# A change to a kernel

A Trainium2 kernel in Tile for eight cores. Each change is traced through the code before it is run; then its result is given, and at the end why.

## The inputs

From the reference program:

~~~python
D_MODEL = 1024
BATCH = 1
SEQ = 512
DEPTH = 1
DEC_BATCH = 1
DEC_SEQ = 256
PAST_LEN = 128
N_HEADS = 8
QK_NOPE = 64
QK_ROPE = 32
V_HEAD = 64
Q_LORA = 384
KV_LORA = 256
ATTN_WIDTH = N_HEADS * V_HEAD
ROPE_THETA = 10000.0
Q_BLOCK = 128
ATTN_SCALE = (QK_NOPE + QK_ROPE) ** -0.5
CONV_CH = D_MODEL - ATTN_WIDTH
CONV_K = 31
CONV_PAD = (CONV_K - 1) // 2
IN_WIDTH = Q_LORA + KV_LORA + QK_ROPE + 2 * CONV_CH
MIX_WIDTH = ATTN_WIDTH + CONV_CH
D_FF = -(-8 * D_MODEL // (3 * 256)) * 256
EPS = 1e-6
kernel_name = "hymba_mla_conformer_encoder"
_first_inputs = setup_float32
_narrow_inputs = setup_float32
~~~

The reference program's inputs, by name, type and shape, before any split over the cores:

~~~text
x_prompt: bfloat16 [1, 512, 1024]
x_sample: bfloat16 [1, 256, 1024]
norm1_g: bfloat16 [1, 1024]
w_in: bfloat16 [1, 1024, 1696]
q_norm_g: bfloat16 [1, 384]
w_uq: bfloat16 [1, 384, 768]
kv_norm_g: bfloat16 [1, 256]
w_ukv: bfloat16 [1, 256, 1024]
dw_w: bfloat16 [1, 31, 512]
dw_b: bfloat16 [1, 512]
conv_ln_g: bfloat16 [1, 512]
conv_ln_b: bfloat16 [1, 512]
attn_out_g: bfloat16 [1, 512]
conv_out_g: bfloat16 [1, 512]
w_out: bfloat16 [1, 1024, 1024]
norm2_g: bfloat16 [1, 1024]
w_gate: bfloat16 [1, 1024, 2816]
w_up: bfloat16 [1, 1024, 2816]
w_down: bfloat16 [1, 2816, 1024]
final_g: bfloat16 [1024]
~~~

## The kernel

This version passes the check below.

~~~python
import numpy as np
import concourse.bass as bass
import concourse.tile as tile
from concourse import mybir
from concourse.libnrt import PhysicalAddress, get_dma_mask_from_physical, logical_to_physical_core_id
BF = mybir.dt.bfloat16
FH = mybir.dt.float16
F32 = mybir.dt.float32
ALU = mybir.AluOpType
AF = mybir.ActivationFunctionType
AX = mybir.AxisListType
ET = mybir.EngineType
G8 = [list(range(8))]
ALL = ("core_a", "core_b", "hbm")
D = 1024
EPS = 1e-6
SCALE = float(96 ** -0.5)
TA, TB = 64, 32
NT = TA + TB
TG = 32
NFF = 11
def input_shard_spec():
    return {
        "x_prompt": (None, ALL, None),
        "x_sample": (None, ALL, None),
        "w_uq": (None, None, ALL),
        "w_ukv": (None, None, ALL),
        "dw_w": (None, None, ALL),
        "dw_b": (None, ALL),
        "w_gate": (None, None, "hbm"),
        "w_up": (None, None, "hbm"),
        "w_down": (None, "hbm", None),
    }
def _route(arm, to_rank):
    lg = arm.logical - arm.logical % 8 + to_rank
    ph = logical_to_physical_core_id(lg, arm.node_id_4, trn_type="TRN2")
    pa = PhysicalAddress.from_phys(ph, node_id=arm.node_id_4)
    mask = get_dma_mask_from_physical(int(arm) % 128, ph)
    return dict(pid=pa.pnc, routing_id=pa.rid), mask
def _first_bits(mask, n):
    bits = [i for i in range(16) if mask >> i & 1][:n]
    assert len(bits) == n
    return sum(1 << b for b in bits)
def _tables():
    inv = (1.0 / (np.float32(10000.0) ** (np.arange(0, 32, 2, dtype=np.float32) / np.float32(32)))).astype(np.float32)
    ang = np.arange(512, dtype=np.float32)[:, None] * inv[None, :]
    cos, sin = np.cos(ang).astype(np.float32), np.sin(ang).astype(np.float32)
    c2 = np.concatenate([cos, cos], 1)
    s2 = np.concatenate([-sin, sin], 1)
    q = np.ones((128, 512), np.float32)
    q[64:96], q[96:128] = c2.T, s2.T
    q *= np.float32(SCALE)
    k = np.zeros((8, NT, 64), np.float32)
    for r in range(8):
        k[r, :TA, :32], k[r, :TA, 32:] = c2[64 * r:64 * r + 64], s2[64 * r:64 * r + 64]
        k[r, TA:, :32], k[r, TA:, 32:] = c2[32 * r:32 * r + 32], s2[32 * r:32 * r + 32]
    return q.astype(np.float16), k
def kernel(tc, ins, outs):
    nc = tc.nc
    V, S, P, T = nc.vector, nc.scalar, nc.gpsimd, nc.tensor
    pid = nc.sync.partition_id()
    qtab_np, ktab_np = _tables()
    qtab_d = nc.inline_tensor(qtab_np, name="qtab_d")
    ktab_d = nc.inline_tensor(ktab_np.reshape(8 * NT, 64), name="ktab_d")
    SYNC = mybir.DependencyInfo(mybir.DependencyClass.Sync, mybir.DependencyReason.DATA)
    w_in = ins["w_in"][0]
    with tc.sbuf_pool(name="const", bufs=1) as cp, \
         tc.sbuf_pool(name="work", bufs=2) as wp, \
         tc.psum_pool(name="ps", bufs=1) as pp, \
         tc.manual_schedule(engines={ET.PE, ET.DVE, ET.Activation, ET.SP}):
        turn = [0]
        def ps(name, cols=512, dt=F32, bank=None):
            if bank is None:
                bank, turn[0] = turn[0], (turn[0] + 1) % 8
            return pp.tile([128, cols], dt, name=name, tag=f"b{bank}")
        xs = cp.tile([NT, D], BF, name="xs")
        nc.sync.dma_start(out=xs[0:TA], in_=ins["x_prompt"][0])
        nc.scalar.dma_start(out=xs[TA:NT], in_=ins["x_sample"][0])
        wA = cp.tile([128, 8, 672], BF, name="wA")
        wc = cp.tile([128, 8, 128], BF, name="wc")
        w_in_v = w_in.rearrange("(p k) n -> p k n", k=8)
        g1 = cp.tile([128, 8], BF, name="g1")
        nc.scalar.dma_start(out=g1[:], in_=ins["norm1_g"][0].rearrange("(p k) -> p k", k=8))
        def ld(out, in_):
            return nc.sync.dma_start(out=out, in_=in_)
        gqkv = cp.tile([128, 6], BF, name="gqkv")
        V.memset(gqkv[:], 1.0)
        ktab = cp.tile([NT, 64], F32, name="ktab")
        wuq = cp.tile([128, 3, 96], BF, name="wuq")
        wukv = cp.tile([128, 2, 128], BF, name="wukv")
        dwl = cp.tile([16, 128], BF, name="dwl")
        V.memset(dwl[:], 0.0)
        dww = ins["dw_w"][0]
        for c in range(4):
            ld(wA[:, 2 * c:2 * c + 2, :], w_in_v[:, 2 * c:2 * c + 2, 0:672])
            if c == 1:
                ld(gqkv[:, 0:2], ins["kv_norm_g"][0].rearrange("(p k) -> p k", k=2))
            if c == 2:
                ld(gqkv[:, 3:6], ins["q_norm_g"][0].rearrange("(p k) -> p k", k=3))
        ld(ktab[:], ktab_d[bass.ds(pid * NT, NT), :])
        ld(dwl[0:16, 0:64], dww[0:31:2, :])
        ld(dwl[0:15, 64:128], dww[1:31:2, :])
        ld(wuq[:], ins["w_uq"][0].rearrange("(p k) n -> p k n", k=3))
        ld(wukv[:], ins["w_ukv"][0].rearrange("(p k) n -> p k n", k=2))
        for c in range(2):
            ld(wc[:, :, 64 * c:64 * c + 64], w_in_v[:, :, bass.ds(pid * 64 + (672 + 512 * c), 64)])
        qtab = cp.tile([128, 512], FH, name="qtab")
        ld(qtab[:], qtab_d[:, :])
        lng = cp.tile([128, 4, 4], BF, name="lng")
        for i, n in enumerate(("conv_ln_g", "conv_ln_b", "conv_out_g", "attn_out_g")):
            ld(lng[:, i, :], ins[n][0].rearrange("(p k) -> p k", k=4))
        dwb = cp.tile([128, 64], BF, name="dwb")
        ld(dwb[:], ins["dw_b"][0:1, :].to_broadcast([128, 64]))
        g2 = cp.tile([128, 8], BF, name="g2")
        ld(g2[:], ins["norm2_g"][0].rearrange("(k p) -> p k", k=8))
        xg = cp.tile([128, 3, 256], BF, name="xg")
        for g in range(3):
            src = (ins["x_sample"][0], ins["x_prompt"][0][0:32], ins["x_prompt"][0][32:64])[g]
            ld(xg[:, g, :], src.rearrange("t (h n) -> h t n", h=4))
        actw = cp.tile([128, 4], F32, name="actw")
        V.memset(actw[:], 0.0)
        S.activation(actw[:], actw[:], AF.Exp)
        zz = cp.tile([128, 512], BF, name="zz")
        V.memset(zz[:], 0.0)
        ident = cp.tile([128, 128], BF, name="ident")
        P.memset(ident[:], 0.0)
        P.affine_select(out=ident[:], in_=ident[:], compare_op=ALU.not_equal, fill=1.0, base=0,
                        pattern=[[-1, 128]], channel_multiplier=1)
        negh = cp.tile([128, 4], F32, name="negh")
        V.memset(negh[:], -0.5)
        onesb = cp.tile([128, 1], BF, name="onesb")
        V.memset(onesb[:], 1.0)
        idenh = cp.tile([128, 128], FH, name="idenh")
        V.tensor_copy(idenh[:], ident[:])
        U = cp.tile([128, 544 + 288], BF, name="U")
        P.memset(U[:], 0.0)
        vaug = cp.tile([128, 6, 65], BF, name="vaug")
        P.memset(vaug[:], 1.0)
        krr = cp.tile([NT, 128], FH, name="krr")
        P.memset(krr[:], 0.0)
        def warm(n):
            pw = ps("pw")
            for i in range(n):
                T.matmul(pw[:, 0:512], lhsT=zz[:, 0:128], rhs=zz[:], start=True, stop=True)
        warm(14)
        def rsq(dst, src, scale, n, eps=EPS):
            t = wp.tile([128, 4], F32, name="rsq_t", tag="rsq_t", bufs=4)
            p = dst.shape[0]
            V.tensor_scalar(t[:p, :n], src, scale, eps, op0=ALU.mult, op1=ALU.add)
            return P.tensor_tensor(dst, t[:p, :n], negh[:p, :n], op=ALU.pow)
        junk = cp.tile([128, D], BF, name="junk")
        ssx = cp.tile([NT, 1], F32, name="ssx")
        S.activation(junk[:NT, :], xs[:], AF.Square, accum_out=ssx[:])
        r1 = cp.tile([NT, 1], F32, name="r1")
        rsq(r1[:], ssx[:], 1.0 / D, 1)
        h1 = cp.tile([NT, D], FH, name="h1")
        V.tensor_scalar(h1[:], xs[:], r1[:], None, op0=ALU.mult)
        xT = cp.tile([128, 8, NT], FH, name="xT")
        for h in range(2):
            pt = ps("pt", 1024, FH)
            for k in range(4):
                T.transpose(pt[:, k * NT:(k + 1) * NT], h1[:, bass.ds(4 * h + k, 128, step=8)], idenh[:NT, :NT])
            xT_i = V.tensor_tensor(xT[:, 4 * h:4 * h + 4, :], pt[:, 0:4 * NT].rearrange("p (k t) -> p k t", k=4),
                            g1[:, 4 * h:4 * h + 4].unsqueeze(2).to_broadcast([128, 4, NT]), op=ALU.mult)
        fold = cp.tile([128, 4, 32], F32, name="fold")
        fold1 = cp.tile([128, 32], F32, name="fold1")
        V.tensor_reduce(fold1[:], ident[:].rearrange("p (h t) -> p t h", h=4), axis=AX.X, op=ALU.add)
        V.tensor_copy(fold[:], fold1[:].unsqueeze(1).to_broadcast([128, 4, 32]))
        fold = fold[:].rearrange("p h t -> p (h t)")
        sel = cp.tile([64, 2, 4, 32], F32, name="sel")
        for g in range(2):
            V.tensor_copy(sel[:, g], ident[0:64, 32 * g:32 * g + 32].unsqueeze(1).to_broadcast([64, 4, 32]))
        xall = cp.tile([128, 8, 8, NT], FH, name="xall", tag="big")
        with tc.collective(replica_groups=G8, shared_outs=[xall[:]], sems=1, stream="xg") as cc:
            n1 = cc.remote_dma_broadcast_einops(xall[:], xT[:], remote_sem=cc.sems[0], repeat="R p c t -> S p R c t")
            cc.wait_inc(cc.sems[0], n1, acquire=[xall[:]])
        warm(2)
        pcq = ps("pcq")
        pkv = ps("pkv")
        for k in range(8):
            T.matmul(pkv[:NT, 0:288], lhsT=xT[:, k, :], rhs=wA[:, k, 384:672], start=k == 0, stop=k == 7)
            T.matmul(pcq[:NT, 0:384], lhsT=xT[:, k, :], rhs=wA[:, k, 0:384], start=k == 0, stop=k == 7)
        warm(4)
        pdw = ps("pdw", 1024, BF)
        T.transpose(pdw[:, 0:16], dwl[:], ident[0:16, 0:16])
        warm(2)
        ssq = cp.tile([NT, 2], F32, name="ssq")
        S.activation(junk[:NT, 0:256], pkv[:NT, 0:256], AF.Square, scale=1.0 / 16.0, accum_out=ssq[:, 1:2])
        S.activation(junk[:NT, 256:640], pcq[:NT, 0:384], AF.Square, scale=float(384 ** -0.5), accum_out=ssq[:, 0:1])
        ka = cp.tile([NT, 32], F32, name="ka")
        kb = cp.tile([NT, 32], F32, name="kb")
        V.tensor_tensor(ka[:], pkv[:NT, 256:288], ktab[:, 0:32], op=ALU.mult)
        V.tensor_tensor(kb[:, 0:16], pkv[:NT, 272:288], ktab[:, 32:48], op=ALU.mult)
        V.tensor_tensor(kb[:, 16:32], pkv[:NT, 256:272], ktab[:, 48:64], op=ALU.mult)
        V.tensor_tensor(krr[:, 64:96], ka[:], kb[:], op=ALU.add)
        V.tensor_tensor(krr[:, 96:128], ka[:], kb[:], op=ALU.add)
        scl = cp.tile([NT, 2], F32, name="scl")
        scl_i = rsq(scl[:], ssq[:], 1.0, 2)
        cqs = cp.tile([NT, 384], FH, name="cqs")
        ckvs = cp.tile([NT, 256], FH, name="ckvs")
        V.tensor_scalar(ckvs[:], pkv[:NT, 0:256], scl[:, 1:2], None, op0=ALU.mult)
        S.activation(cqs[:], pcq[:NT, 0:384], AF.Copy, scale=scl[:, 0:1])
        plt = ps("plt", 1024, FH)
        for c in range(2):
            T.transpose(plt[:, c * NT:(c + 1) * NT], ckvs[:, bass.ds(c, 128, step=2)], idenh[:NT, :NT])
        T.transpose(plt[:, 2 * NT:3 * NT], krr[:], idenh[:NT, :NT])
        for c in range(3):
            T.transpose(plt[:, (3 + c) * NT:(4 + c) * NT], cqs[:, bass.ds(c, 128, step=3)], idenh[:NT, :NT])
        warm(4)
        pl6 = plt[:, 0:6 * NT].rearrange("p (k t) -> p k t", k=6)
        mB = cp.tile([128, 6, TB], FH, name="mB")
        mA = cp.tile([128, 6, TA], FH, name="mA")
        V.tensor_tensor(mB[:], pl6[:, :, TA:NT], gqkv[:].unsqueeze(2).to_broadcast([128, 6, TB]), op=ALU.mult)
        mA_i = V.tensor_tensor(mA[:], pl6[:, :, 0:TA], gqkv[:].unsqueeze(2).to_broadcast([128, 6, TA]), op=ALU.mult)
        wq2 = cp.tile([128, 3, 128], BF, name="wq2")
        S.copy(wq2[:, :, 0:96], wuq[:])
        S.copy(wq2[:, :, 96:112], wuq[:, :, 80:96])
        S.copy(wq2[:, :, 112:128], wuq[:, :, 64:80])
        mask = cp.tile([128, 64], F32, name="mask")
        V.tensor_tensor(mask[:], ident[:, 0:64], ident[:, 64:128], op=ALU.add)
        wcol = cp.tile([128, 16], F32, name="wcol")
        V.tensor_scalar(wcol[:], pdw[:, 0:16], 0.5, None, op0=ALU.mult)
        dg = cp.tile([128, 16, 64], BF, name="dg")
        P.tensor_tensor(dg[:], mask[:].unsqueeze(1).to_broadcast([128, 16, 64]), wcol[:].unsqueeze(2).to_broadcast([128, 16, 64]), op=ALU.mult)
        aB = cp.tile([128, 8, 6, TB], FH, name="aB")
        aA = cp.tile([128, 8, 6, TA], FH, name="aA")
        with tc.collective(replica_groups=G8, shared_outs=[aB[:], aA[:]], sems=2, stream="ag") as cc:
            n1 = cc.remote_dma_broadcast_einops(aB[:], mB[:], remote_sem=cc.sems[0], repeat="R p c t -> S p R c t")
            n2 = cc.remote_dma_broadcast_einops(aA[:], mA[:], remote_sem=cc.sems[1], repeat="R p c t -> S p R c t")
            cc.wait_inc(cc.sems[0], n1, acquire=[aB[:]])
            cc.wait_inc(cc.sems[1], n2, acquire=[aA[:]])
        chain = [mA_i.ins.name] * 4
        def late(out, in_):
            d = nc.sync.dma_start(out=out, in_=in_)
            tc.add_manual_dep(d.ins, chain[-4], SYNC, reason="throttle")
            chain.append(d.ins.name)
        wout = cp.tile([128, 8, D], BF, name="wout")
        w_out = ins["w_out"][0]
        for half in (1, 0):
            v = w_out[512 * half:512 * half + 512].rearrange("(p k) n -> p k n", k=4)
            for j in range(4):
                late(wout[:, 4 * half + j:4 * half + j + 1, :], v[:, j:j + 1, :])
        wg = cp.tile([128, 8, NFF * 128], BF, name="wg")
        wu = cp.tile([128, 8, NFF * 128], BF, name="wu")
        wd = cp.tile([128, NFF, D], BF, name="wd")
        gv = ins["w_gate"][0].rearrange("(k p) n -> p k n", k=8)
        uv = ins["w_up"][0].rearrange("(k p) n -> p k n", k=8)
        dv = ins["w_down"][0].rearrange("(i p) n -> p i n", p=128)
        for lo, hi in ((0, 384), (384, 768), (768, 1152), (1152, 1408)):
            for w, v in ((wg, gv), (wu, uv)):
                for k in (0, 4):
                    late(w[:, k:k + 4, lo:hi], v[:, k:k + 4, lo:hi])
        for i in range(NFF):
            late(wd[:, i:i + 1], dv[:, i:i + 1])
        fg = cp.tile([128, 256], BF, name="fg")
        for h in range(4):
            late(fg[h * 32:(h + 1) * 32], ins["final_g"][None, h * 256:(h + 1) * 256].to_broadcast([32, 256]))
        OPS, BANK = {}, {}
        def op(name, eng, dur, deps, fn, lat=0.0, alloc=None, rd=()):
            assert name not in OPS and all(d in OPS for d in deps), name
            OPS[name] = (eng, dur, tuple(deps), fn, lat, alloc, tuple(rd) + ((alloc,) if alloc else ()))
        def ext(name, at):
            op(name, None, at, (), None)
        def dve(n):
            return 0.07 + n * 1.04e-3
        def act(n):
            return 0.14 + n * 0.83e-3
        for name, at in (("xall", 23.2), ("dg", 24.6), ("agB", 25.6), ("agA", 27.8), ("woC", 32.5), ("woA", 35.7),
                         ("w0", 40.5), ("w1", 45.4), ("w2", 50.2), ("w3", 53.6), ("wd", 62.5)):
            ext(name, at)
        SQ = "BA"
        SEQ = ((0, 256, aB, TB, 2), (256, 512, aA, TA, 4))
        GROUPS = ((0,), (1, 2))
        def rsq_op(name, deps, dst, src, scale, n, rd=()):
            op(name, "D", 0.07, deps, lambda: rsq(dst(), src(), scale, n), lat=0.7 + 0.15 * n, rd=rd)
        th = cp.tile([64, 768], F32, name="th")
        ybs = [cp.tile([128, 2, 64], BF, name="ybB"), cp.tile([128, 4, 64], BF, name="ybA")]
        yts = [cp.tile([TB, 8, 64], BF, name="ytB"), cp.tile([TA, 8, 64], BF, name="ytA")]
        kT = cp.tile([128, 768], FH, name="kT")
        qT = cp.tile([128, 768], FH, name="qT")
        ob = cp.tile([128, 6, 64], BF, name="ob")
        ats = [cp.tile([TB, 8, 64], BF, name="atB"), cp.tile([TA, 8, 64], BF, name="atA")]
        lnf = cp.tile([128, 2, 4], F32, name="lnf")
        cog = cp.tile([128, 4], F32, name="cog")
        def lnprep():
            V.tensor_copy(lnf[:], lng[:, 0:2, :])
            V.tensor_scalar(cog[:], lng[:, 2, :], 0.5, None, op0=ALU.mult)
        op("lnprep", "D", 0.14, ["agB"], lnprep)
        def branch(si):
            q = SQ[si]
            off, n, a, tr, nk = SEQ[si]
            base, ts, o6 = (544, 0)[si], (slice(TA, NT), slice(0, TA))[si], off // 128
            tt = (TB, TA)[si]
            def uproj():
                for k in range(8):
                    T.matmul(BANK["pu" + q][:, 0:n], lhsT=wc[:, k, :], rhs=xall[:, :, k, ts], start=k == 0, stop=k == 7)
            op("u" + q, "P", 8 * n / 1950, ["xall"], uproj, alloc="pu" + q)
            op("th" + q, "A", act(n), ["u" + q], lambda: S.activation(th[:, off:off + n], BANK["pu" + q][64:128, 0:n], AF.Tanh, scale=0.5), rd=["pu" + q])
            op("u1" + q, "D", dve(n), ["th" + q], lambda: V.scalar_tensor_tensor(
                U[0:64, base + 15:base + 15 + n], th[:, off:off + n], 1.0, BANK["pu" + q][0:64, 0:n], op0=ALU.add, op1=ALU.mult), rd=["pu" + q])
            op("u2" + q, "D", 0.07 + n * 0.26e-3, ["u1" + q], lambda: V.tensor_copy(
                U[64:128, base + 14:base + 14 + n], U[0:64, base + 15:base + 15 + n]), lat=0.1)
            def conv(i):
                for tap in range(16):
                    T.matmul(BANK["py" + q][:, i * 64:(i + 1) * 64],
                             lhsT=U[:, bass.ds(base + i + 2 * tap, 128, step=nk)], rhs=dg[:, tap, :],
                             start=tap == 0, stop=tap == 15)
            for i in range(nk):
                op(f"cv{q}{i}", "P", 0.56, ["u2" + q, "dg"] + ([f"cv{q}{i - 1}"] if i else []), lambda i=i: conv(i),
                   alloc=None if i else "py" + q, rd=["py" + q] if i else ())
            def yb():
                V.tensor_tensor(ybs[si][:], BANK["py" + q][:, 0:64 * nk].rearrange("p (i c) -> p i c", i=nk),
                                dwb[:].unsqueeze(1).to_broadcast([128, nk, 64]), op=ALU.add)
                with tc.collective(replica_groups=G8, shared_outs=[yts[si][:]], sems=1, stream=f"yt{si}") as cc:
                    n1 = cc.remote_dma_broadcast_einops(yts[si][:], ybs[si][:], remote_sem=cc.sems[0], rearrange="R (S a) i c -> S (a i) R c")
                    cc.wait_inc(cc.sems[0], n1, acquire=[yts[si][:]])
            op("yb" + q, "D", dve(64 * nk), [f"cv{q}{nk - 1}"], yb, lat=2.7, rd=["py" + q])
            def mk():
                for c in range(2):
                    T.matmul(BANK["pk" + q][0:64, 0:n], lhsT=wukv[:, c, 0:64], rhs=a[:, :, c, :], start=c == 0, stop=c == 1)
            def mq_():
                for c in range(3):
                    T.matmul(BANK["pq" + q][:, 0:n], lhsT=wq2[:, c, :], rhs=a[:, :, 3 + c, :], start=c == 0, stop=c == 2)
            def mvv():
                per = 128 // tr
                for r in range(8):
                    b, kt = r % per, r // per
                    for c in range(2):
                        T.matmul(BANK["pv" + q][b * tr:(b + 1) * tr, kt * 64:(kt + 1) * 64], lhsT=a[:, r, c, :], rhs=wukv[:, c, 64:128], start=c == 0, stop=c == 1)
            op("mk" + q, "P", 2 * n / 1950, ["ag" + q], mk, alloc="pk" + q)
            op("mq" + q, "P", 3 * n / 1950, ["ag" + q], mq_, alloc="pq" + q)
            op("mv" + q, "P", 0.6, ["ag" + q], mvv, alloc="pv" + q)
            op("kc" + q, "A", act(n) * 0.9, ["mk" + q], lambda: S.copy(kT[0:64, off:off + n], BANK["pk" + q][0:64, 0:n]), rd=["pk" + q])
            op("kr" + q, "A", act(n), ["ag" + q], lambda: S.copy(kT[64:128, off:off + n].rearrange("p (r t) -> p r t", r=8), a[64:128, :, 2, :]))
            op("qc" + q, "D", dve(n), ["mq" + q], lambda: V.tensor_tensor(qT[:, off:off + n], BANK["pq" + q][:, 0:n], qtab[:, 0:n], op=ALU.mult), rd=["pq" + q])
            op("vc" + q, "D", dve(64 * nk), ["mv" + q], lambda: V.tensor_copy(
                vaug[:, o6:o6 + nk, 0:64], BANK["pv" + q][:, 0:nk * 64].rearrange("p (k d) -> p k d", k=nk)), rd=["pv" + q])
            nm, pr, prT = {}, {}, {}
            def mx(i):
                nm[i] = cp.tile([128, 1], F32, name=f"nm{q}{i}")
                V.tensor_reduce(nm[i][:], BANK[f"sc{q}{i}"][:, 0:n], axis=AX.X, op=ALU.max, negate=True)
            def ex(i):
                pr[i] = cp.tile([128, n], BF, name=f"pr{q}{i}")
                S.activation(pr[i][:], BANK[f"sc{q}{i}"][:, 0:n], AF.Exp, bias=nm[i][:])
            def fl(i):
                for kt in range(nk):
                    T.transpose(BANK[f"pt{q}{i}"][:, kt * 128:(kt + 1) * 128], pr[i][:, kt * 128:(kt + 1) * 128], ident[:])
            def fc(i, eng):
                prT[i] = cp.tile([128, n], BF, name=f"prT{q}{i}")
                (S.copy if eng == "A" else V.tensor_copy)(prT[i][:], BANK[f"pt{q}{i}"][:, 0:n])
            def pv(i):
                for kt in range(nk):
                    T.matmul(BANK["po" + q][:, i * 65:(i + 1) * 65], lhsT=prT[i][:, kt * 128:(kt + 1) * 128], rhs=vaug[:, o6 + kt, :], start=kt == 0, stop=kt == nk - 1)
            def norm():
                rc = cp.tile([128, nk], F32, name="rc" + q)
                p3 = BANK["po" + q][:, 0:nk * 65].rearrange("p (i c) -> p i c", i=nk)
                V.reciprocal(rc[:], p3[:, :, 64])
                V.tensor_tensor(ob[:, o6:o6 + nk, :], p3[:, :, 0:64], rc[:].unsqueeze(2).to_broadcast([128, nk, 64]), op=ALU.mult)
                with tc.collective(replica_groups=G8, shared_outs=[ats[si][:]], sems=1, stream=f"at{si}") as cc:
                    n1 = cc.remote_dma_broadcast_einops(ats[si][:], ob[:, o6:o6 + nk, :], remote_sem=cc.sems[0], rearrange="R (S a) i c -> S (a i) R c")
                    cc.wait_inc(cc.sems[0], n1, acquire=[ats[si][:]])
            for i in range(nk):
                op(f"sc{q}{i}", "P", 0.05 + n / 1950, ["kc" + q, "kr" + q, "qc" + q], lambda i=i: T.matmul(
                    BANK[f"sc{q}{i}"][:, 0:n], lhsT=qT[:, bass.ds(off + i, 128, step=nk)], rhs=kT[:, off:off + n], start=True, stop=True), alloc=f"sc{q}{i}")
                op(f"mx{q}{i}", "D", dve(n), [f"sc{q}{i}"], lambda i=i: mx(i), rd=[f"sc{q}{i}"])
                op(f"ex{q}{i}", "A", act(n), [f"mx{q}{i}"], lambda i=i: ex(i), rd=[f"sc{q}{i}"])
                op(f"fl{q}{i}", "P", nk * 0.075, [f"ex{q}{i}"], lambda i=i: fl(i), alloc=f"pt{q}{i}")
                eng = "D" if i % 2 == 0 else "A"
                op(f"fc{q}{i}", eng, dve(n) * 0.6 if eng == "D" else act(n) * 0.85, [f"fl{q}{i}"], lambda i=i, e=eng: fc(i, e), rd=[f"pt{q}{i}"])
                op(f"pv{q}{i}", "P", nk * 0.045, [f"fc{q}{i}", "vc" + q] + ([f"pv{q}{i - 1}"] if i else []), lambda i=i: pv(i),
                   alloc=None if i else "po" + q, rd=["po" + q] if i else ())
            op("nr" + q, "D", 0.22 + dve(64 * nk), [f"pv{q}{nk - 1}"], norm, lat=2.8, rd=["po" + q])
            ytf = yts[si][:].rearrange("p r c -> p (r c)")
            mv = cp.tile([tt, 2], F32, name="mv" + q)
            rln = cp.tile([tt, 1], F32, name="rln" + q)
            zn = cp.tile([tt, 512], BF, name="zn" + q)
            vv = cp.tile([128, 4, tt], F32, name="vv" + q)
            tv = cp.tile([128, 4, tt], F32, name="tv" + q)
            u2 = cp.tile([128, 4, tt], BF, name="u2" + q)
            sq = cp.tile([128, 4, tt], BF, name="sq" + q)
            u3 = cp.tile([128, 4, tt], BF, name="u3" + q)
            rut = cp.tile([tt, 1], F32, name="rut" + q)
            ng = len(GROUPS[si])
            ruh = cp.tile([128, ng], F32, name="ruh" + q)
            def bn():
                st6 = cp.tile([tt, 6], F32, name="st6" + q)
                V.bn_stats(st6[:], ytf)
                V.bn_aggr(mv[:], st6[:])
                rsq(rln[:], mv[:, 1:2], 1.0, 1)
            def zT():
                for j in range(4):
                    T.transpose(BANK["pz" + q][:, j * tt:(j + 1) * tt], zn[:, bass.ds(j, 128, step=4)], ident[:tt, :tt])
            def vvf():
                V.tensor_tensor(vv[:], BANK["pz" + q][:, 0:4 * tt].rearrange("p (k t) -> p k t", k=4),
                                lnf[:, 0, :].unsqueeze(2).to_broadcast([128, 4, tt]), op=ALU.mult)
                V.tensor_tensor(vv[:], vv[:], lnf[:, 1, :].unsqueeze(2).to_broadcast([128, 4, tt]), op=ALU.add)
            def pss():
                for j in range(4):
                    T.matmul(BANK["ss" + q][0:tt, 0:1], lhsT=sq[:, j, :], rhs=onesb[:], start=j == 0, stop=j == 3)
            def spread(dst, src):
                for m in range(ng):
                    T.matmul(dst[:, m:m + 1], lhsT=sel[0:tt, m].rearrange("p h t -> p (h t)"), rhs=src, start=True, stop=True)
            def proj(bank, lhs, m, w0):
                for j in range(4):
                    for h in range(4):
                        T.matmul(BANK[bank][h * 32:(h + 1) * 32, 0:256], lhsT=lhs[:, j, 32 * m:32 * m + 32],
                                 rhs=wout[:, w0 + j, h * 256:(h + 1) * 256], start=j == 0, stop=j == 3)
            op("bn" + q, "D", 0.95, ["yb" + q, "lnprep"], bn, lat=0.8)
            op("zn" + q, "D", 0.33, ["bn" + q], lambda: V.tensor_scalar(zn[:], ytf, mv[:, 0:1], rln[:], op0=ALU.subtract, op1=ALU.mult))
            op("zT" + q, "P", 0.25, ["zn" + q], zT, alloc="pz" + q)
            op("vv" + q, "D", 2 * dve(4 * tt) + 0.13, ["zT" + q], vvf, rd=["pz" + q])
            op("tv" + q, "A", act(4 * tt), ["vv" + q], lambda: S.activation(tv[:], vv[:], AF.Tanh, scale=0.5))
            op("us" + q, "D", dve(4 * tt), ["tv" + q], lambda: V.scalar_tensor_tensor(u2[:], tv[:], 1.0, vv[:], op0=ALU.add, op1=ALU.mult))
            op("sq" + q, "A", act(4 * tt), ["us" + q], lambda: S.activation(sq[:], u2[:], AF.Square))
            op("u3" + q, "D", dve(4 * tt), ["us" + q], lambda: V.tensor_tensor(
                u3[:], u2[:], cog[:].unsqueeze(2).to_broadcast([128, 4, tt]), op=ALU.mult))
            op("ss" + q, "P", 0.2, ["sq" + q], pss, alloc="ss" + q)
            rsq_op("rut" + q, ["ss" + q], lambda: rut[:], lambda: BANK["ss" + q][0:tt, 0:1], 0.25 / 512, 1, rd=["ss" + q])
            op("sr" + q, "P", 0.15, ["rut" + q], lambda: spread(BANK["sr" + q], rut[:]), alloc="sr" + q)
            op("ruh" + q, "D", 0.07, ["sr" + q], lambda: V.tensor_copy(ruh[:], BANK["sr" + q][:, 0:ng]), rd=["sr" + q])
            xas, x1s_ = [], []
            for m, g in enumerate(GROUPS[si]):
                xa = cp.tile([128, 256], F32, name=f"x1a{g}")
                xas.append(xa)
                op(f"pu{g}", "P", 0.7, ["u3" + q, "woC"], lambda m=m, g=g: proj(f"pu{g}", u3, m, 4), alloc=f"pu{g}")
                op(f"xa{g}", "D", 0.4, [f"pu{g}", "ruh" + q], lambda m=m, g=g, xa=xa: V.scalar_tensor_tensor(
                    xa[:], BANK[f"pu{g}"][:, 0:256], ruh[:, m:m + 1], xg[:, g, :], op0=ALU.mult, op1=ALU.add), rd=[f"pu{g}"])
            at = ats[si][:].rearrange("p r c -> p (r c)")
            ssa = cp.tile([tt, 1], F32, name="ssa" + q)
            aT = cp.tile([128, 4, tt], BF, name="aT" + q)
            ra = cp.tile([128, ng], F32, name="ra" + q)
            ss2 = cp.tile([128, ng], F32, name="ss2" + q)
            r2 = cp.tile([128, ng], F32, name="r2" + q)
            hp = cp.tile([128, 2, ng, 8, 32], BF, name="hp" + q)
            HP.append(hp)
            jk = cp.tile([128, 512], BF, name="jk" + q)
            def patT():
                for j in range(4):
                    T.transpose(BANK["pa" + q][:, j * tt:(j + 1) * tt], at[:, bass.ds(j, 128, step=4)], ident[:tt, :tt])
            op("ssa" + q, "A", act(512) + 0.09, ["nr" + q], lambda: S.activation(jk[:tt, 0:512], at, AF.Square, accum_out=ssa[:]))
            op("paT" + q, "P", 0.25, ["nr" + q], patT, alloc="pa" + q)
            op("aT" + q, "D", dve(4 * tt), ["paT" + q], lambda: V.tensor_tensor(
                aT[:], BANK["pa" + q][:, 0:4 * tt].rearrange("p (k t) -> p k t", k=4),
                lng[:, 3, :].unsqueeze(2).to_broadcast([128, 4, tt]), op=ALU.mult), rd=["pa" + q])
            op("sa" + q, "P", 0.15, ["ssa" + q], lambda: spread(BANK["sa" + q], ssa[:]), alloc="sa" + q)
            rsq_op("ra" + q, ["sa" + q], lambda: ra[:], lambda: BANK["sa" + q][:, 0:ng], 1.0 / 512, ng, rd=["sa" + q])
            for m, g in enumerate(GROUPS[si]):
                x1 = cp.tile([128, 256], F32, name=f"x1{g}")
                x1s_.append(x1)
                X1.append(x1)
                op(f"pm{g}", "P", 0.7, ["aT" + q, "woA"], lambda m=m, g=g: proj(f"pm{g}", aT, m, 0), alloc=f"pm{g}")
                op(f"x1{g}", "D", 0.4, [f"pm{g}", "ra" + q, f"xa{g}"], lambda m=m, g=g: V.scalar_tensor_tensor(
                    x1s_[m][:], BANK[f"pm{g}"][:, 0:256], ra[:, m:m + 1], xas[m][:], op0=ALU.mult, op1=ALU.add), rd=[f"pm{g}"])
                op(f"s2{g}", "A", act(256) + 0.09, [f"x1{g}"], lambda m=m: S.activation(
                    jk[:, 0:256], x1s_[m][:], AF.Square, accum_out=ss2[:, m:m + 1]))
            op("pf" + q, "P", 0.15, [f"s2{g}" for g in GROUPS[si]], lambda: T.matmul(
                BANK["pf" + q][:, 0:ng], lhsT=fold, rhs=ss2[:], start=True, stop=True), alloc="pf" + q)
            rsq_op("r2" + q, ["pf" + q], lambda: r2[:], lambda: BANK["pf" + q][:, 0:ng], 1.0 / D, ng, rd=["pf" + q])
            h2s = []
            def phT(m, g):
                for c in range(2):
                    T.transpose(BANK[f"ph{g}"][:, c * 128:(c + 1) * 128], h2s[m][:, c * 128:(c + 1) * 128], ident[:])
            def hpf(m, g):
                V.tensor_tensor(hp[:, 0, m].rearrange("p (h c) t -> p c h t", h=4),
                                BANK[f"ph{g}"][:, 0:256].rearrange("p (c h t) -> p c h t", c=2, h=4),
                                g2[:].rearrange("p (h c) -> p c h", h=4).unsqueeze(3).to_broadcast([128, 2, 4, 32]), op=ALU.mult)
                if m == ng - 1:
                    with tc.collective(replica_groups=G8, shared_outs=[hp[:, 1]], sems=1, stream=f"hx{si}") as cc:
                        for arm in tc.SwitchCoreId([ET.Pool], n=128):
                            to, mask_ = _route(arm, (arm.logical % 8) ^ 1)
                            cc.remote_dma(hp[:, 1].rearrange("p a k t -> p (a k t)"), hp[:, 0].rearrange("p a k t -> p (a k t)"),
                                          remote_sem=cc.sems[0], dma_engine_mask=_first_bits(mask_, 16), **to)
                        cc.wait_inc(cc.sems[0], 16, acquire=[hp[:, 1]], expected_ns=2000)
            for m, g in enumerate(GROUPS[si]):
                h2 = cp.tile([128, 256], BF, name=f"h2{g}")
                h2s.append(h2)
                op(f"h2{g}", "D", 0.27, ["r2" + q], lambda m=m: V.tensor_scalar(h2s[m][:], x1s_[m][:], r2[:, m:m + 1], None, op0=ALU.mult))
                op(f"ph{g}", "P", 0.2, [f"h2{g}"], lambda m=m, g=g: phT(m, g), alloc=f"ph{g}")
                op(f"hp{g}", "D", 0.34, [f"ph{g}"] + ([f"hp{g - 1}"] if m else []), lambda m=m, g=g: hpf(m, g), lat=2.5 if m == ng - 1 else 0.0, rd=[f"ph{g}"])
            nt = 64 * ng
            hh = cp.tile([128, NFF, 2, ng, 32], BF, name="hh" + q)
            HH.append(hh)
            tg = {}
            def gu(i):
                for w, ww in enumerate((wg, wu)):
                    for k in range(8):
                        T.matmul(BANK[f"gu{q}{i}"][:, w * nt:(w + 1) * nt], lhsT=ww[:, k, i * 128:(i + 1) * 128], rhs=hp[:, :, :, k, :], start=k == 0, stop=k == 7)
            def gt(i):
                tg[i] = wp.tile([128, 128], F32, name="tg", bufs=8)
                S.activation(tg[i][:, 0:nt], BANK[f"gu{q}{i}"][:, 0:nt], AF.Tanh, scale=0.5)
            def gh(i):
                tu = wp.tile([128, 128], F32, name="tu", bufs=2)
                V.scalar_tensor_tensor(tu[:, 0:nt], tg[i][:, 0:nt], 1.0, BANK[f"gu{q}{i}"][:, 0:nt], op0=ALU.add, op1=ALU.mult)
                V.tensor_tensor(hh[:, i].rearrange("p a b c -> p (a b c)"), tu[:, 0:nt], BANK[f"gu{q}{i}"][:, nt:2 * nt], op=ALU.mult)
            for i in range(NFF):
                op(f"gu{q}{i}", "P", 16 * nt / 1950, [f"hp{GROUPS[si][-1]}", f"w{i // 3}"] + ([f"gu{q}{i - 1}"] if i else []), lambda i=i: gu(i), alloc=f"gu{q}{i}")
                op(f"gt{q}{i}", "A", act(nt), [f"gu{q}{i}"], lambda i=i: gt(i), rd=[f"gu{q}{i}"])
                op(f"gh{q}{i}", "D", 2 * dve(nt) + 0.13, [f"gt{q}{i}"], lambda i=i: gh(i), rd=[f"gu{q}{i}"])
        HP, X1, HH, GALL = [], [], [], []
        branch(0)
        branch(1)
        def tail(g):
            si, gg = ((0, 0), (1, 0), (1, 1))[g]
            hh, q = HH[si], SQ[si]
            x2 = cp.tile([128, 256], F32, name=f"x2{g}")
            x3 = cp.tile([128, 256], F32, name=f"x3{g}")
            sp = cp.tile([128, 256], BF, name=f"sp{g}")
            rp = cp.tile([128, 256], BF, name=f"rp{g}")
            yo = cp.tile([128, 256], BF, name=f"yo{g}")
            ss3 = cp.tile([128, 1], F32, name=f"ss3{g}")
            r3 = cp.tile([128, 1], F32, name=f"r3{g}")
            j3 = cp.tile([128, 256], BF, name=f"j3{g}")
            def down(bank, which):
                for i in range(NFF):
                    for h in range(4):
                        T.matmul(BANK[bank][h * 32:(h + 1) * 32, 0:256], lhsT=hh[:, i, which, gg, :],
                                 rhs=wd[:, i, h * 256:(h + 1) * 256], start=i == 0, stop=i == NFF - 1)
            def send():
                S.copy(sp[:], BANK[f"dp{g}"][:, 0:256])
                with tc.collective(replica_groups=G8, shared_outs=[rp[:]], sems=1, stream=f"rx{g}") as cc:
                    for arm in tc.SwitchCoreId([ET.Pool], n=128):
                        to, mask_ = _route(arm, (arm.logical % 8) ^ 1)
                        cc.remote_dma(rp[:], sp[:], remote_sem=cc.sems[0], dma_engine_mask=_first_bits(mask_, 16), **to)
                    cc.wait_inc(cc.sems[0], 16, acquire=[rp[:]], expected_ns=2000)
            def out():
                V.scalar_tensor_tensor(yo[:], x3[:], r3[:], fg[:], op0=ALU.mult, op1=ALU.mult)
                if not GALL:
                    GALL.append(cp.tile([128, 3, 8, 256], BF, name="gall", tag="big"))
                ga = GALL[0][:, g]
                with tc.collective(replica_groups=G8, shared_outs=[ga], sems=1, stream=f"ga{g}") as cc:
                    n1 = cc.remote_dma_broadcast_einops(ga, yo[:], remote_sem=cc.sems[0], repeat="R p n -> S p R n")
                    cc.wait_inc(cc.sems[0], n1, acquire=[ga])
                for h in range(4):
                    dst = outs[(1, 0, 0)[g]][0].rearrange("(r t) n -> t r n", r=8)
                    dst = dst[(0, 0, 32)[g]:(0, 0, 32)[g] + 32, :, h * 256:(h + 1) * 256]
                    nc.sync.dma_start(out=dst, in_=ga[h * 32:(h + 1) * 32])
            op(f"dp{g}", "P", 1.5, [f"gh{q}{NFF - 1}", "wd"], lambda: down(f"dp{g}", 1), alloc=f"dp{g}")
            op(f"sp{g}", "A", act(256), [f"dp{g}"], send, lat=2.5, rd=[f"dp{g}"])
            op(f"do{g}", "P", 1.5, [f"dp{g}"], lambda: down(f"do{g}", 0), alloc=f"do{g}")
            op(f"x2{g}", "D", 0.34, [f"sp{g}"], lambda: V.scalar_tensor_tensor(x2[:], rp[:], 0.5, X1[g][:], op0=ALU.mult, op1=ALU.add))
            op(f"x3{g}", "D", 0.34, [f"x2{g}", f"do{g}"], lambda: V.scalar_tensor_tensor(
                x3[:], BANK[f"do{g}"][:, 0:256], 0.5, x2[:], op0=ALU.mult, op1=ALU.add), rd=[f"do{g}"])
            op(f"s3{g}", "A", act(256) + 0.09, [f"x3{g}"], lambda: S.activation(j3[:], x3[:], AF.Square, accum_out=ss3[:]))
            op(f"pf{g}", "P", 0.15, [f"s3{g}"], lambda: T.matmul(BANK[f"pf{g}"][:, 0:1], lhsT=fold, rhs=ss3[:], start=True, stop=True), alloc=f"pf{g}")
            rsq_op(f"r3{g}", [f"pf{g}"], lambda: r3[:], lambda: BANK[f"pf{g}"][:, 0:1], 1.0 / D, 1, rd=[f"pf{g}"])
            op(f"yo{g}", "D", 0.4, [f"r3{g}"], out, lat=8.0)
        for g in range(3):
            tail(g)
        names = list(OPS)
        rank = {}
        for n in reversed(names):
            rank[n] = OPS[n][1] * (OPS[n][0] is not None) + OPS[n][4] + 0.2
        succ = {n: [] for n in names}
        for n in names:
            for d in OPS[n][2]:
                succ[d].append(n)
        for n in reversed(names):
            rank[n] += max((rank[m] for m in succ[n]), default=0.0)
        first = ("pu0", "xa0", "pm0", "x10", "s20", "h20", "ph0", "hp0")
        for n in names:
            if (n.rstrip("0123456789")[-1:] == "B" or n in first) and n[0] != "g":
                rank[n] += 25.0
        end, busy = {}, {"P": 22.0, "D": 22.0, "A": 22.0}
        left = {}
        for n in names:
            for b in set(OPS[n][6]):
                left[b] = left.get(b, 0) + 1
        slots = [[22.0, None] for _ in range(8)]
        where, order, todo = {}, [], []
        for n in names:
            if OPS[n][0] is None:
                end[n] = OPS[n][1]
            else:
                todo.append(n)
        F16 = {f"pz{q}" for q in SQ} | {f"pa{q}" for q in SQ} | {f"ph{g}" for g in range(3)}
        def start_of(n):
            eng, _, deps, _, _, alloc, _ = OPS[n]
            t = busy[eng]
            for d in deps:
                de = OPS[d][0]
                t = max(t, end[d] + (OPS[d][4] if de else 0.0) + (0.07 if de == eng else 0.0 if de is None else 0.25 if "P" in (de, eng) else 0.12))
            if alloc:
                free = [s[0] for s in slots if s[1] is None]
                if not free:
                    return None
                t = max(t, min(free) + 0.1)
            return t
        while todo:
            cand = [(start_of(n), n) for n in todo if all(d in end for d in OPS[n][2])]
            cand = [c for c in cand if c[0] is not None]
            t0 = min(c[0] for c in cand)
            n = max((c for c in cand if c[0] <= t0 + 0.1), key=lambda c: rank[c[1]])[1]
            t = start_of(n)
            eng, dur, _, _, _, alloc, rd = OPS[n]
            end[n] = busy[eng] = t + dur
            if alloc:
                s_ = min((s for s in slots if s[1] is None), key=lambda s: s[0])
                s_[1] = alloc
                where[alloc] = slots.index(s_)
            for b in set(rd):
                left[b] -= 1
                if not left[b]:
                    slots[where[b]][:] = [max(end[n], slots[where[b]][0]), None]
                else:
                    slots[where[b]][0] = max(end[n], slots[where[b]][0])
            order.append(n)
            todo.remove(n)
        for n in order:
            alloc = OPS[n][5]
            if alloc:
                half = alloc in F16 or alloc[:2] == "pt"
                BANK[alloc] = ps("k_" + alloc, 1024 if half else 512, BF if half else F32, bank=where[alloc])
            OPS[n][3]()
~~~

## The check

Each version is built for the chip and then run in the instruction-level simulator with its race detector on. The run must end, and the outputs must be finite and agree with the reference within bounds. A version can fail by a data race, a semaphore race, a deadlock, NaN or inf, wrong values, a read of memory that it has not written, or a refusal by the build. The simulator fills memory that was never written with NaN and refuses most reads of bytes that still belong to an earlier tile. Tile gives a tile its slot at its first write; tiles of one tag take their slots in the order in which the code first writes them, while other ready work may be reordered; a deadlock over slots is found when the kernel is built. The race detector takes semaphore waits and drains, with what follows from them, as order. Queue order serves between TensorE's matmuls and transposes, except in the row-tile case below; on another engine it does not order a compute instruction's write after an earlier compute instruction's read, whatever the distance. It also counts as data races, when nothing orders them, two engines on one PSUM bank and 32-partition quadrant, reads included; two matmuls from different row tiles of one tiling mode into one bank and quadrant; and two Pool instructions in which different Q7 cores both read or both write the same 16 partitions, the cores being counted from each operand's start partition. A wait on an engine's compute instruction covers its earlier compute instructions. Most reads of SBUF or PSUM bytes last written under another tensor's name are refused, padding included.

## Change 1, to the kernel above

~~~diff
--- before.py
+++ after.py
@@ -76,7 +76,7 @@
         xs = cp.tile([NT, D], BF, name="xs")
         nc.sync.dma_start(out=xs[0:TA], in_=ins["x_prompt"][0])
         nc.scalar.dma_start(out=xs[TA:NT], in_=ins["x_sample"][0])
-        wA = cp.tile([128, 8, 672], BF, name="wA")
+        wA = cp.tile([128, 8, 672], BF, name="wA", tag="big")
         wc = cp.tile([128, 8, 128], BF, name="wc")
         w_in_v = w_in.rearrange("(p k) n -> p k n", k=8)
         g1 = cp.tile([128, 8], BF, name="g1")
@@ -170,7 +170,7 @@
         sel = cp.tile([64, 2, 4, 32], F32, name="sel")
         for g in range(2):
             V.tensor_copy(sel[:, g], ident[0:64, 32 * g:32 * g + 32].unsqueeze(1).to_broadcast([64, 4, 32]))
-        xall = cp.tile([128, 8, 8, NT], FH, name="xall", tag="big")
+        xall = cp.tile([128, 8, 8, NT], FH, name="xall")
         with tc.collective(replica_groups=G8, shared_outs=[xall[:]], sems=1, stream="xg") as cc:
             n1 = cc.remote_dma_broadcast_einops(xall[:], xT[:], remote_sem=cc.sems[0], repeat="R p c t -> S p R c t")
             cc.wait_inc(cc.sems[0], n1, acquire=[xall[:]])
@@ -255,6 +255,9 @@
         fg = cp.tile([128, 256], BF, name="fg")
         for h in range(4):
             late(fg[h * 32:(h + 1) * 32], ins["final_g"][None, h * 256:(h + 1) * 256].to_broadcast([32, 256]))
+        gall = cp.tile([128, 3, 8, 256], BF, name="gall", tag="big")
+        for g in range(3):
+            P.memset(gall[:, g].rearrange("p r n -> p (r n)").bitcast(F32), 0.0)
         OPS, BANK = {}, {}
         def op(name, eng, dur, deps, fn, lat=0.0, alloc=None, rd=()):
             assert name not in OPS and all(d in OPS for d in deps), name
@@ -525,11 +528,15 @@
             def out():
                 V.scalar_tensor_tensor(yo[:], x3[:], r3[:], fg[:], op0=ALU.mult, op1=ALU.mult)
                 if not GALL:
-                    GALL.append(cp.tile([128, 3, 8, 256], BF, name="gall", tag="big"))
+                    GALL.append(gall)
                 ga = GALL[0][:, g]
                 with tc.collective(replica_groups=G8, shared_outs=[ga], sems=1, stream=f"ga{g}") as cc:
-                    n1 = cc.remote_dma_broadcast_einops(ga, yo[:], remote_sem=cc.sems[0], repeat="R p n -> S p R n")
-                    cc.wait_inc(cc.sems[0], n1, acquire=[ga])
+                    for arm in tc.SwitchCoreId([ET.Pool], n=128):
+                        r = arm.logical % 8
+                        to, mask_ = _route(arm, 0)
+                        cc.remote_dma(ga[:, r], yo[:], remote_sem=cc.sems[0], dma_engine_mask=_first_bits(mask_, 8), **to)
+                        if r == 0:
+                            cc.wait_inc(cc.sems[0], 8 * 8, acquire=[ga], expected_ns=2000)
                 for h in range(4):
                     dst = outs[(1, 0, 0)[g]][0].rearrange("(r t) n -> t r n", r=8)
                     dst = dst[(0, 0, 32)[g]:(0, 0, 32)[g] + 32, :, h * 256:(h + 1) * 256]
~~~

### Trace

1. The diff, hunk by hunk.
 - `wA` gains `tag="big"`: pool `cp` (bufs=1), shape [128, 8, 672] BF.
 - `xall` loses `tag="big"`, so its default tag is its own name: [128, 8, 8, 96] FH.
 - After the `fg` loads, `gall` [128, 3, 8, 256] BF with `tag="big"` is created, with three Pool memsets through an F32 view.
 - In `out()`, the list receives the outer `gall` instead of a new tile.
 - The gather changes from a broadcast einops to a `SwitchCoreId` with one `remote_dma` per arm to rank 0. The mask has 8 engines. The wait for 64 stands under `if r == 0`. The `nc.sync.dma_start` stores to `outs` are unchanged.

2. Space. Previously `big` held max(12288, 12288) = 12288 bytes per partition and `wA` held 8·672·2 = 10752, together 23040. Now `xall` holds 12288 and `big` holds max(10752, 12288) = 12288, together 24576. Growth is 1536 bytes. The largest tiles are `wout` at 16384 and `wg`, `wu`, `wd` at 22528 each, which makes 83968. With 24576 the sum is 108544, and the remaining tiles are mostly 0.5 to 6 KiB. The growth is small and no suspicion stays open here.

3. Slot order in `big`. First writes occur in the order `wA` (loads `ld(wA[:, 2 * c:2 * c + 2, :], ...)`), then `gall` (`P.memset`). Can the memset overwrite weights still in use? The last readers of `wA` are the `pkv` and `pcq` matmuls at k=7, and both are written earlier in the program. Tile's release of `wA` depends on all its accessors, so the memset waits for those matmuls.
 Could that wait block Pool work that the matmuls need? They need `xT`, hence `h1`, `r1`, and the Pool `pow` in `rsq`. That `pow` is written before the memset. The memset has no slot until the release of `wA`, whose readers depend on the `pow`; hoisting the memset over it would need a slot that is not free. No cycle closes.

4. `xall` in its own slot. It is written by the "xg" collective and read by `uproj` through `rhs=xall[:, :, k, ts]`. Those readers formerly had to end before `gall`; that edge is gone together with the sharing. Nothing else uses the slot, so nothing is lost.

5. The memsets. `gall[:, g]` is [128, 8, 256]; flattened it is 2048 BF elements, or 1024 F32 values per partition. Starts are 0, 4096 and 8192 bytes, all multiples of 4. The target is SBUF, which Pool may write, and the value 0.0 has the same bits in both types. All three start at partition 0, so each Q7 core stays on its own 16 partitions and the byte ranges are disjoint. Every byte of `gall` is therefore written under that name on each core before any read. NaN from unwritten memory is ruled out.

6. Memset against remote writes. On rank 0, can another core's row land before the local memset? The tile is named in `shared_outs=[ga]`, and the collective is traced after the memset, so Tile sees the overlap and orders the local entry into the collective after it. The code shows no separate handshake with peers; the language gives collectives ready signals for which peers wait. How the builder places them is not printed. No printed line opens a race here.

7. Destinations and shapes. `_route(arm, 0)` computes `arm.logical - arm.logical % 8 + 0`. For logical 0 it is 0, for logical 3 it is 0, for logical 7 it is 0. The arm for r writes `ga[:, r]`, [128, 256], from `yo`, [128, 256]. Rows r = 0, 3, 7 occupy bytes 0 to 511, 1536 to 2047 and 3584 to 4095 of each group. Eight senders fill eight disjoint rows, so no two remote writes meet.
 The `_first_bits(mask_, 8)` assertion needs eight set bits for each route to rank 0. The mask's contents come from a library call that is left out, so that condition cannot be settled from the lines.

8. Semaphore count. The passing exchange uses 16 mask bits and `wait_inc(cc.sems[0], 16, ...)`, consistent with one increment per engine in the mask. With eight bits, a sender gives 8. Eight senders, rank 0 included, give 64, which equals `8 * 8`. Only the full sum can meet the wait, so one early sender, or seven (56), cannot. Each group has its own collective and stream `ga{g}`, with one semaphore. On ranks 1 to 7 nothing arrives and no arm waits, so there is no wait without an increment. A hang is not shown.

9. The wait in a conditional arm. Does the store on rank 0 follow the arrivals? The Pool arm for r=0 does the wait with `acquire=[ga]`, and the later SP stores read `ga`. The switch is written before the stores, and Tile is to make the SP reads follow the acquiring instruction. How an acquire taken in just one arm is recorded is not printed. No contradiction shows, though this remains a possible source of a build refusal or a race.

10. What the other ranks store. The lines after the collective are outside the switch and run on every core: `for h in range(4):` ... `nc.sync.dma_start(out=dst, in_=ga[h * 32:(h + 1) * 32])`. On rank 0, `ga` holds all eight rows. On rank 3, who writes `ga`? Its own `remote_dma` targets rank 0, not its local tile. The other seven senders target rank 0 too. The sole local writer is `P.memset(..., 0.0)`. Rank 3 thus stores zeros.
 For g=0 the destination is `outs[1][0]` seen as `t r n` with r=8: 32 tokens times 8 ranks times 256 columns, for h = 0 to 3. That is the whole 256 by 1024 sample output, all zero. For g=1 and g=2, t = 0 to 31 and 32 to 63 cover the prompt output, all zero too. Ranks 1 to 7 behave alike; even their own row is zero locally.

11. Can zeros be acceptable? Previously the broadcast used `repeat="R p n -> S p R n"`, so every core held every row and each stored the complete output. The code shards only inputs, through `input_shard_spec`; no output line restricts the result to rank 0. If the outputs of every core are compared, seven cores disagree with the reference. If `outs` were one memory shared by all cores, unordered stores of zeros would compete with rank 0's result. Only a comparison confined to rank 0's own copy would accept this, and the lines that would say so are left out.

12. Lifetime of the sender's data. `yo` is a distinct `cp` tile per group and is not rewritten, so a slow remote read of it meets no later writer.

13. Weighing. Slot reuse, memset legality, row disjointness and the count of 64 close. The unproven points are the route masks and the wait inside one arm. The finding independent of schedule is step 10: ranks 1 to 7 write finite zeros over the full outputs. The forecast is wrong values, with a comparison confined to rank 0 as the main way it could still pass.

Verdict before the run: it gives wrong values (chance of passing: 32 in 100).

### Result

The version passed the check.

## Why change 1 passed

A near version read memory that it had not written, or went out of bounds:

~~~text
concourse.bass_interp.WorkerFailure: Worker process crashed during simulation: 7 (exit code 1)
Worker 7 raised RuntimeError: Attempt to read data for sbuf tensor gall_2398 (id: 216) accessed memory that's potentially conflicting with
- xall_215 (line 173, id: 38)
~~~

From that version to this one:

~~~diff
--- before.py
+++ after.py
@@ -77,5 +77,5 @@
         nc.sync.dma_start(out=xs[0:TA], in_=ins["x_prompt"][0])
         nc.scalar.dma_start(out=xs[TA:NT], in_=ins["x_sample"][0])
-        wA = cp.tile([128, 8, 672], BF, name="wA")
+        wA = cp.tile([128, 8, 672], BF, name="wA", tag="big")
         wc = cp.tile([128, 8, 128], BF, name="wc")
         w_in_v = w_in.rearrange("(p k) n -> p k n", k=8)
@@ -171,5 +171,5 @@
         for g in range(2):
             V.tensor_copy(sel[:, g], ident[0:64, 32 * g:32 * g + 32].unsqueeze(1).to_broadcast([64, 4, 32]))
-        xall = cp.tile([128, 8, 8, NT], FH, name="xall", tag="big")
+        xall = cp.tile([128, 8, 8, NT], FH, name="xall")
         with tc.collective(replica_groups=G8, shared_outs=[xall[:]], sems=1, stream="xg") as cc:
             n1 = cc.remote_dma_broadcast_einops(xall[:], xT[:], remote_sem=cc.sems[0], repeat="R p c t -> S p R c t")
@@ -256,4 +256,7 @@
         for h in range(4):
             late(fg[h * 32:(h + 1) * 32], ins["final_g"][None, h * 256:(h + 1) * 256].to_broadcast([32, 256]))
+        gall = cp.tile([128, 3, 8, 256], BF, name="gall", tag="big")
+        for g in range(3):
+            P.memset(gall[:, g].rearrange("p r n -> p (r n)").bitcast(F32), 0.0)
         OPS, BANK = {}, {}
         def op(name, eng, dur, deps, fn, lat=0.0, alloc=None, rd=()):
@@ -526,5 +529,5 @@
                 V.scalar_tensor_tensor(yo[:], x3[:], r3[:], fg[:], op0=ALU.mult, op1=ALU.mult)
                 if not GALL:
-                    GALL.append(cp.tile([128, 3, 8, 256], BF, name="gall", tag="big"))
+                    GALL.append(gall)
                 ga = GALL[0][:, g]
                 with tc.collective(replica_groups=G8, shared_outs=[ga], sems=1, stream=f"ga{g}") as cc:
~~~

The easiest place to break was the store on ranks 1 to 7. Each core runs `nc.sync.dma_start(out=dst, in_=ga[h * 32:(h + 1) * 32])`, yet every `remote_dma` goes to rank 0 through `_route(arm, 0)`. The line that makes the read legal is `P.memset(gall[:, g].rearrange("p r n -> p (r n)").bitcast(F32), 0.0)`: three trips write all 12288 bytes per partition under the name `gall`.

The near version has the same gather, but no memset, and makes `gall` late in the slot of `xall`. Worker 7 then read `gall` over bytes last written as `xall`, as the message says. The deciding rule is the check's: most reads of SBUF or PSUM bytes last written under another tensor's name are refused, this store's among them.

The slot moves let the memset stand early: all readers of `wA` are written before it, whereas `uproj`, which reads `xall`, is written later. Keeping `xall` in `big` with the early memset was not run.

The count also closes: 8 senders × 8 engines = 64. `wait_inc` only declares the count; the join pads the other arms to 64, so no rank hangs.

Ranks 1 to 7 store zeros. Since the run passed, the comparison very likely takes rank 0's output only; no printed line says so.

On a chip. No chip run of this version is shown, and a pass in the simulator leaves that open.

The trace in hindsight. Step 13 turned "ranks 1 to 7 write finite zeros over the full outputs" into wrong values. The zeros in step 10 are real; the unchecked assumption is that their outputs are compared, which step 11 itself left open. The printed code leaned the other way: `_route(arm, 0)`, the wait only under `if r == 0` and a deliberate zero fill form a gather to one rank. The fill serves no numerical purpose, only making the other ranks' reads legal; that pointed to a result taken from rank 0. Step 5 had found this protection but gave it little weight.

Step 8's "on ranks 1 to 7 ... no arm waits" is incomplete: their stores after the join depend on the largest announced count, 64, which the join pads up. Step 9's "The Pool arm for r=0 does the wait" is false: this `wait_inc`, as called here, executes nothing and holds no engine, inside the switch arm too. The rule of the join closes the rest of step 9, which was left open: on rank 0 the stores, as later reads of `ga`, wait for 64. Step 6 left the memset against arriving rows unproven; the run reported no race there. The other sums recount correctly.

To carry over. When a broadcast becomes a gather to one rank while every rank still reads the buffer, check who writes it locally under that name on the other ranks, and separately whose output is compared before calling their filler values a fault.
